# A change to a kernel

A Trainium2 kernel in raw Bass. Each change is traced through the code before it is run; then its result is given, and at the end why.

## The inputs

From the reference program:

~~~python
D_MODEL = 2048
BATCH = 1
SEQ = 256
DEPTH = 1
D_MIX = D_MODEL
D_FOURIER = D_MIX // 2
N_FOURIER_GROUPS = 4
FOURIER_GROUP = D_FOURIER // N_FOURIER_GROUPS
D_MLSTM = D_MIX - D_FOURIER
N_MLSTM_HEADS = 4
HEAD_V = D_MLSTM // N_MLSTM_HEADS
HEAD_QK = HEAD_V // 2
D_QK = N_MLSTM_HEADS * HEAD_QK
N_GATES = 4 * N_MLSTM_HEADS
D_IN = D_FOURIER + 2 * D_QK + 2 * D_MLSTM + N_GATES
CHUNK = 64
D_FF = 5632
CONV_W = 3
N_MOD = 6
EPS = 1e-6
M_INIT = -1e30
SSM_WIDTH = 1024
SSM_GROUP = 16
SSM_GROUPS = SSM_WIDTH // SSM_GROUP
SSM_STATE = 64
DT_MIN = 1e-3
DT_MAX = 1e-1
N_HEADS = 16
N_KV = 4
HEADS_PER_KV = N_HEADS // N_KV
HEAD_DIM = 64
CMP_LEN = 32
CMP_STRIDE = 16
CMP_HID = 256
SEL_BLOCK = 64
N_SEL = 16
WINDOW = 512
Q_BLOCK = 128
SEL_FORCE = 1e4
NEG_INF = -1e30
N_BUCKETS = 32
MAX_DIST = 1024
Q_COLS = N_HEADS * HEAD_DIM
KV_COLS = N_KV * HEAD_DIM
NSA_GATE_COLS = 3 * N_HEADS
IN_COLS = SSM_WIDTH + Q_COLS + 6 * KV_COLS + NSA_GATE_COLS + 2 * D_MODEL
def setup_inputs(seed=0):
    out = dict(first_inputs(seed))
    for name, value in second_inputs(seed + 1).items():
        if name != "x":
            out[name + "_2"] = value
    return out
def setup_inputs(seed=0):
    import zlib
    import numpy as np
    out = dict(_drawn_inputs(seed))
    spreads = {}
    factors = {'norm1_w': 6.776,
     'mlstm_norm_w': 8.0,
     'norm2_w': 7.417,
     'b_conv': 7.484,
     'ssm_a_re_2': 200.0,
     'cmp_pos_2': 6.415,
     'ffn2_post_g_2': 3.473,
     'ssm_a_im_2': 31.44,
     'ssm_log_dt_2': 33.72,
     'ssm_b_re_2': 43.624,
     'ssm_b_im_2': 43.52,
     'ssm_c_re_2': 43.784,
     'ssm_c_im_2': 43.64}
    for name, (base, spread) in spreads.items():
        noise = np.random.default_rng([zlib.crc32(name.encode()), seed]).standard_normal(out[name].shape)
        drawn = base * np.exp(spread * noise) if base else spread * noise
        out[name] = jnp.asarray(drawn.astype(out[name].dtype))
    for name, factor in factors.items():
        out[name] = (out[name] * factor).astype(out[name].dtype)
    return out
~~~

## The kernel

This version passes the check below. Parts that the changes do not touch are left out, as marked.

~~~python
import math
from contextlib import ExitStack
import numpy as np
import concourse.bass as bass
from concourse import mybir
F32 = mybir.dt.float32
F32R = mybir.dt.float32r
ACT = mybir.ActivationFunctionType
ALU = mybir.AluOpType
AX = mybir.AxisListType
ds = bass.ds
P = 128
T = 256
MT = T // P
D = 2048
KC = D // P
FF = 5632
FC = FF // P
# ... lines 19 to 22 left out
HALF = 1024
# ... lines 24 to 27 left out
GB_IN2 = GA_IN2 + D
# ... lines 29 to 31 left out
ST = 32
# ... lines 33 to 37 left out
    def then(self, ins):
        self.n += 1
        ins.then_inc(self.sem, 1)
        self.eng.wait_ge(self.sem, self.n)
def stream_plan():
    order = [("in_tiles", 16, 16), ("in_rows", 16, 16), ("ada2", KC, 0), ("out1", 16, 16)]
# ... lines 44 to 51 left out
    plan, unit, split = {"ada": (0, 0, ADA)}, ADA, 0
# ... lines 53 to 61 left out
def build(nc, I, out):
# ... lines 63 to 68 left out
    def sb(name, cols, dt=F32, at=None, parts=P):
        at = here[0] if at is None else at
# ... lines 71 to 80 left out
    x_nat = sb("x_nat", MT * D)
# ... lines 82 to 85 left out
    f_nat = sb("f_nat", MT * D)
    RB = here[0]
    row = sb("row", D)
    ident = sb("ident", P)
    cols = sb("cols", 6 * P)
    mod = sb("mod", 96)
    scale_cols = sb("scale_cols", 2 * KC)
    csilu = sb("csilu", KC)
    bgate = sb("bgate", 4)
    stats = sb("stats", 32)
    TT = here[0]
    turn = sb("turn", 2 * 512)
# ... lines 98 to 102 left out
    wf_row = [sb(f"wf_row{h}", HALF, at=XT + 24576 + 4096 * h) for h in range(2)]
# ... lines 104 to 129 left out
    scrap = sb("scrap", D, at=OV)
    mod_row = [sb(f"mod_row{b}", 512, at=TT + 6144 + 2048 * b) for b in range(2)]
    late_ring = [sb("late0", HALF, at=FN + 8192), sb("late1", HALF, at=OV + 41024),
                 sb("late2", HALF, at=RB + 4096), sb("late3", HALF, at=FN + 4096)]
    late_gate = [sb(f"late_f{k}", HALF, at=FN + 4096 * k) for k in range(4)]
    late_acc = [sb("acc_g1", D, at=XN), sb("acc_s2", D, at=XN + 8192), None,
                sb("acc_g2", D, at=RB)]
# ... lines 137 to 194 left out
    gates_dram = nc.dram_tensor("gates_scratch", [2, D], F32).ap()
    rev_dram = nc.dram_tensor("rev_scratch", [16, P, 384], F32).ap()
    bias_dram = nc.dram_tensor("bias_scratch", [P, 480], F32).ap()
    x_dram = nc.dram_tensor("x_scratch", [P, MT * D], F32).ap()
# ... lines 199 to 208 left out
    names = """const_in tab_in tab_ready raw_turned cols_made c_in csilu_made mod_made x_in
        ada_used mod_summed late_acc mod_turned norm_ssq norm_var norm_std norm_xhat norm_rs piece_made norm_turned norm_scaled norm_hi norm_done
# ... lines 211 to 224 left out
    S = {n: sem(n) for n in names}
# ... lines 226 to 232 left out
    def bank(b, a=0, n=512, parts=P):
        return ps[0:parts, b * 512 + a:b * 512 + a + n]
    def chunk(t, k, m=None):
        t, at = (t[0], 2 * k * T + t[1]) if isinstance(t, tuple) else (t, k * T)
        return t[:, at:at + T] if m is None else t[:, at + m * P:at + (m + 1) * P]
# ... lines 238 to 241 left out
    def turned_duo(g):
        return turn[:, g % 2 * 512:(g % 2 + 1) * 512].rearrange("p (k t) -> p k t", t=T)
# ... lines 244 to 247 left out
    C_CONV = (P, 2 * P, 3 * P)
# ... lines 249 to 251 left out
    C_CB, C_ARE = 4 * P, 4 * P + 88
# ... lines 253 to 256 left out
    NEW_AT = {4: 24, 6: 38, 8: 52}
    QUARTER_AT = {1: 0, 2: 1, 4: 2, 6: 3, 8: 4}
    X_SPAN = ((0, HALF), (HALF, 512), (HALF + 512, 512))
    def span(p, m):
        a, n = X_SPAN[p]
        return slice(m * D + a, m * D + a + n)
# ... lines 263 to 266 left out
    def _(sp):
        def load(name, body_units, n_iter, fetch):
            first, split, _ = plan[name]
            def body(i, fresh):
                for u in range(body_units):
                    moves = fetch(i, u)
                    if name == "ada":
                        if u >= SLOTS or not fresh:
                            sp.wait_ge(S["ada_used"], i * body_units + u - SLOTS + 1)
                    elif name == "in_tiles" and fresh:
                        sp.wait_ge(S["ada_used"], ADA - SLOTS + u + 1)
                    elif name == "ada2" and u < SLOTS:
                        sp.wait_ge(split_made, split - SLOTS + u + 1)
                    elif name == "ada2":
                        sp.wait_ge(S["ada_used"], ADA + 2 + u - SLOTS + 1)
                    elif name == "out1" and fresh and u < SLOTS:
                        sp.wait_ge(S["ada_used"], ADA + 2 + KC - SLOTS + u + 1)
                    elif u >= SLOTS or not fresh:
                        sp.wait_ge(split_made, split + (i * body_units + u - SLOTS + 1))
                    for dst, src in moves:
                        sp.dma_start(dst, src).then_inc(landed[u % SLOTS], 16)
            if name in ("ada", "in_tiles", "ada2", "out1"):
# ... lines 289 to 294 left out
            elif n_iter > start:
                with sp.Fori(start, n_iter) as i:
# ... lines 297 to 301 left out
        def rows(w, r0, per_half, off=0):
            view = w[r0:r0 + 2 * P * per_half, :].rearrange("(c k p) n -> c p k n", p=P, k=2)
            return lambda i, u: [(slot(u % SLOTS).rearrange("p (k n) -> p k n", k=2),
                                  view[u % per_half][:, :, ds(i * HALF + (off + u // per_half * HALF), HALF)])]
# ... lines 306 to 319 left out
        load("ada", 16, 2, lambda i, u: [(slot(u % SLOTS), ada[u][:, i * D:(i + 1) * D])])
        load("in_tiles", 4, 4, tiles(I["w_in"]))
        load("in_rows", 8, 2, rows(I["w_in"], 0, 8, off=2048))
        load("ada2", KC, 1, lambda i, u: [(slot(u % SLOTS), ada[u][:, 4 * D:5 * D])])
# ... lines 324 to 333 left out
        for x, w in enumerate(("cmp_k_w1_2", "cmp_v_w1_2")):
            view = I[w].rearrange("(h k p) n -> h p k n", p=P, k=8)
            for u in range(2):
                if x == 0:
                    sp.wait_ge(split_made, mix_split - SLOTS + 1 + u)
                else:
                    sp.wait_ge(direct_used, u + 1)
                sp.dma_start(slot_pair(u), view[u]).then_inc(landed[u], 16)
            for g in (2 * x, 2 * x + 1):
                at = mix_place(g)
                sp.wait_ge(split_made, mix_split + g - 1)
                sp.dma_start(slot_pair(at % SLOTS), column_pair(I[("ssm_glu_w1_2", "ssm_glu_w2_2")[g % 2]], g // 2)).then_inc(landed[at % SLOTS], 16)
        for g in range(4, 16):
            at = mix_place(g)
            if g < 6:
                sp.wait_ge(direct_used, g - 1)
            else:
                sp.wait_ge(split_made, mix_split + g - 3)
            sp.dma_start(slot_pair(at % SLOTS), column_pair(I[("ssm_glu_w1_2", "ssm_glu_w2_2")[g % 2]], g // 2)).then_inc(landed[at % SLOTS], 16)
        for u in range(8):
            sp.wait_ge(split_made, plan["wo"][1] + u - SLOTS + 1)
            sp.dma_start(slot_pair(u % SLOTS), column_pair(I["nsa_w_o_2"], u)).then_inc(landed[u % SLOTS], 16)
# ... lines 356 to 362 stand in the diff
    @block.gpsimd
    def _(pool):
        link = Steps(pool, pool_step)
        link.then(pool.memset(ones1[:, :], 1.0))
        link.then(pool.memset(relb[32:33, :], NEG))
        link.then(pool.memset(ones_col[:, :], 1.0))
        link.then(pool.memset(ones_sq[:, :], 1.0))
        pool.dma_start(x_nat[:, :].rearrange("p (m d) -> p m d", m=MT),
                       I["x"].rearrange("b (m p) d -> p (b m) d", p=P)).then_inc(S["x_in"], 16)
        tab = rowtab[:, :].rearrange("q (t p) -> q t p", p=P)
        def vec(name):
            return I[name].rearrange("(q p) -> q p", p=P)
        conv = I["w_conv"].rearrange("t (q p) -> t q p", p=P)
        loads = [
            (tab[0:96, 0, :], vec("b_ada")), (tab[96:112, 0, :], vec("norm1_w")),
# ... lines 378 to 386 left out
        for dst, src in loads:
# ... lines 388 to 398 left out
        for dst, src in ((dft1, "k_dft1"), (dft2, "k_dft2")):
# ... lines 400 to 402 left out
        def late_source(n):
            at = 2 * D + n // 32 * D + n % 2 * HALF
            return ada[n % 32 // 2][:, at:at + HALF]
        for n in (1, 2, 0, *range(3, 64)):
            if n >= 4:
                pool.wait_ge(S["late_acc"], n - 3)
            elif n == 0:
                pool.wait_ge(S["norm_turned"], 8)
            pool.dma_start(late_ring[n % 4][:, :], late_source(n)).then_inc(late_in[n % 4], 16)
        pool.wait_ge(S["mod_made"], 3)
        pool.dma_start(gates_dram[0].rearrange("(k p) -> p k", p=P), mod[:, 32:48]).then_inc(S["to_dram"], 16)
        pool.wait_ge(S["to_dram"], 16)
        rows_in = [0]
        def spread_row(src, at=0):
# ... lines 417 to 419 left out
            pool.dma_start(row[:, at:D], src.partition_broadcast(P)).then_inc(S["row_in"], 16)
# ... lines 421 to 423 left out
        spread_row(I["mlstm_norm_w"], D - 1024)
        pool.wait_ge(S["mod_turned"], 5)
        pool.dma_start(x_nat[:, :].rearrange("p (m d) -> p m d", m=MT),
                       I["x"].rearrange("b (m p) d -> p (b m) d", p=P)).then_inc(S["x_in"], 16)
        spread_row(gates_dram[0])
        pool.wait_ge(S["norm_turned"], 16)
# ... lines 430 to 434 left out
        pool.dma_start(gates_dram[1].rearrange("(k p) -> p k", p=P), mod[:, 80:96]).then_inc(S["to_dram"], 16)
# ... lines 436 to 438 left out
        for h in range(2):
            pool.dma_start(wf_row[h][:, :], I["norm_f_w"][h * HALF:(h + 1) * HALF].partition_broadcast(P)).then_inc(S["side_in"], 16)
# ... lines 441 to 463 left out
        pool.dma_start(x_dram, x_nat[:, :]).then_inc(S["to_dram"], 16)
# ... lines 465 to 492 left out
        for pr in range(16):
            at = slice(pr % 2 * 512, (pr % 2 + 1) * 512)
# ... lines 495 to 529 left out
        pool.dma_start(x_nat[:, :], x_dram).then_inc(S["x_in"], 16)
# ... lines 531 to 535 left out
    def rows_cols(half, m, n=0, width=HALF, swapped=False):
        at = m * HALF + n * 512
        return ps[:, ds(2048 - half * 2048 + at if swapped else half * 2048 + at, width)]
    def turn_bank(n, g):
        if n == 2:
            return (0, 1, 2, 3, 2, 3, 4, 6)[g]
        return 4 + g % 4 if n else g
# ... lines 543 to 563 left out
    def nothing(*_):
        pass
    def up_phase(eng, split, s2, s3, s1, chunks, split_down, pending=nothing, boundary=None, unroll=False,
                 middle=None, scaled=nothing, s0=nothing):
# ... lines 568 to 587 left out
        last = chunks - 2
# ... lines 589 to 612 left out
        dst = o_nat[:, :].rearrange("p (m h d) -> p h m d", m=2, d=DH)[:, h0:h0 + 4]
# ... lines 614 to 617 left out
    def head_squares(act, h):
        act.wait_ge(S["num_taken"], h + 1)
        for m in range(MT):
            if h + m:
                act.wait_ge(S["h_ssq"], 2 * h + m)
            act.activation(turn[:, 0:256], h_nat[:, m * 1024 + h * 256:m * 1024 + (h + 1) * 256], ACT.Square,
                           accum_out=stats[:, 8 + m * 4 + h:9 + m * 4 + h]).then_inc(S["h_ssq"], 1)
# ... lines 625 to 640 left out
    def _(act):
        link = Steps(act, act_step)
        act.sem_inc(S["tile_copied"], 4)
        def split(name, per_body, i, u):
            first, before, _ = plan[name]
            earlier = first // SLOTS
            act.wait_ge(landed[u % SLOTS], (earlier + u // SLOTS + 1 + i * (per_body // SLOTS)) * 16)
            act.wait_ge(split_used, before + u + 1 + i * per_body)
            act.activation(w_hi[:, u % 2 * UNIT:(u % 2 + 1) * UNIT], slot(u % SLOTS), ACT.Copy).then_inc(hi_made, 1)
# ... lines 650 to 654 left out
            act.activation(w_hi[:, g % 2 * UNIT:(g % 2 + 1) * UNIT], slot(at % SLOTS), ACT.Copy).then_inc(hi_made, 1)
        def square(part, col, count):
            if count:
                act.wait_ge(S["norm_ssq"], count)
            n = part.shape[1]
            act.activation(turn[:, 0:n] if n <= HALF else scrap[:, 0:n], part, ACT.Square,
                           accum_out=stats[:, col:col + 1]).then_inc(S["norm_ssq"], 1)
        def root(e, n=2):
            act.wait_ge(S["norm_var"], ROOT_AT[e] + 1)
            act.activation(stats[:, 20:20 + n], stats[:, 16:16 + n], ACT.Sqrt).then_inc(S["norm_std"], 1)
        def keep_root_table():
            act.activation(stats[:, 31:32], ones_col[:, :], ACT.Sqrt)
        def square_pieces(e, src, p, first=0, step=2):
            for m in range(MT):
                act.wait_ge(S["piece_made"], PIECE_AT[e] + step * p + m + 1 + first // 3)
# ... lines 670 to 684 stand in the diff
            if g >= 2:
                act.wait_ge(S["norm_done"], 8 * n + g - 1)
            half, c = turn[:, g % 2 * 512 + T:(g % 2 + 1) * 512], 2 * g + 1
            link.then(act.activation(half, bank(5 + 2 * (g % 2), 0, T), ACT.Identity, scale=scale[:, c:c + 1],
                                     bias=shift[:, c:c + 1]))
            act.wait_ge(S["norm_scaled"], 8 * n + g + 1)
            act.activation(duo(xt_hi, g), turned_duo(g), ACT.Copy).then_inc(S["norm_hi"], 1)
        def scaled_hi(n, g, gain):
            act.wait_ge(S["norm_turned"], 8 * n + g + 1)
            for k in range(2):
                c = 2 * g + k
                last = act.activation(chunk(xt_hi, c), bank(turn_bank(n, g), k * T, T), ACT.Copy,
                                      scale=cols[:, gain + c:gain + c + 1])
            last.then_inc(S["norm_hi"], 1)
        def ffn(n, boundary, after):
            conv = ffn_w[n]["conv"]
            for part, (f0, chunks) in enumerate(PARTS):
# ... lines 702 to 705 left out
                def e0(j, s):
# ... lines 707 to 711 left out
                    act.activation(turn[:, s * 512:(s + 1) * 512].rearrange("p (a t) -> p a t", t=T),
                                   pair_banks(pb, s)[:, :, 1], ACT.Copy).then_inc(S["pair_e1"], 1)
                def e1(j, s):
                    act.wait_ge(S["pair_sum"], j + (q0 + 3))
                    act.activation(conv_a[:, s * T:(s + 1) * T], turn[:, s * 512:s * 512 + T], ACT.Identity,
                                   scale=cols[:, ds(j + (C_CONV[1] + f0), 1)],
                                   bias=cols[:, ds(j + (C_CB + f0), 1)])
                    act.activation(conv_v[:, s * T:(s + 1) * T], turn[:, s * 512 + T:(s + 1) * 512], ACT.Identity,
                                   scale=cols[:, ds(j + (C_CONV[1] + FC + f0), 1)],
                                   bias=cols[:, ds(j + (C_CB + FC + f0), 1)]).then_inc(S["pair_e1"], 1)
                def e2(j, s):
                    act.wait_ge(S["pair_d1"], j + (q0 + 3))
                    src = conv_a[:, s * T:(s + 1) * T] if conv else turn[:, s * 512:s * 512 + T]
# ... lines 725 to 729 left out
                up_phase(act, lambda i, u: split(name, 4, i, u), e2, e3, e1 if conv else nothing, chunks, split_down,
                         boundary=None if part else boundary, s0=e0)
                for u in range(2, chunks):
                    split_down(u)
                    if part:
                        after(u)
        act.dma_start(conv_a[0:16, 0:P], I["c"].rearrange("b (q p) -> (b q) p", p=P)).then_inc(S["c_in"], 16)
        act.dma_start(ident[:, :], I["k_ident"]).then_inc(S["c_in"], 16)
        act.wait_ge(S["raw_turned"], 1)
        act.activation(csilu[:, :], bank(4, 0, KC), ACT.Silu).then_inc(S["csilu_made"], 1)
        act.wait_ge(S["x_in"], 16)
        act.wait_ge(S["csilu_made"], 1)
        for m in range(MT):
            square(x_nat[:, m * D:(m + 1) * D], m, m)
# ... lines 744 to 750 stand in the diff
        split("in_tiles", 4, 0, 1)
        split("in_tiles", 4, 0, 2)
        copy_tile(0, 0)
        split("in_tiles", 4, 0, 3)
        copy_tile(0, 1)
        with act.Fori(1, 4) as i:
            for u in range(4):
                split("in_tiles", 4, i, u)
                if u < 2:
                    copy_tile(i - 1, u + 2)
                else:
                    copy_tile(i, u - 2)
        for u in range(2):
            split("in_rows", 16, 0, u)
            copy_tile(3, u + 2)
        act.wait_ge(S["wg_in"], 16)
        act.wait_ge(S["norm_turned"], 8)
# ... lines 768 to 770 left out
        for u in range(2, 16):
# ... lines 772 to 779 left out
            elif u == 8:
# ... lines 781 to 783 left out
                act.activation(crow[:, :], crow[:, :], ACT.Exp, scale=-1.0).then_inc(S["f_act"], 1)
# ... lines 785 to 793 left out
        def copy_four1(g):
# ... lines 795 to 801 left out
            act.activation(fours[:, :, 1, P + 1:T], src[:, :, T - 1:P:-1], ACT.Copy,
                           scale=-1.0).then_inc(S["four1_copied"], 1)
        act.wait_ge(S["late_acc"], 64)
        for v in range(2):
            act.activation(fours[:, :, 1, v * P:v * P + 1], ones_sq[:, 0:MT].unsqueeze(2), ACT.Copy, scale=0.0)
# ... lines 807 to 818 left out
        act.activation(ecols[:, 16:32], ecols[:, 16:32], ACT.Exp, scale=-1.0).then_inc(S["f_act"], 1)
# ... lines 820 to 832 left out
        act.activation(stats[:, 16:24], stats[:, 8:16], ACT.Sqrt).then_inc(S["f_act"], 1)
# ... lines 834 to 839 left out
        for u in range(4, 16):
            split("out1", 16, 0, u)
            if u == 12:
                keep_root_table()
                square_pieces(1, x_nat, 0)
        def enter_ffn0(split):
            split(0)
            square_pieces(1, x_nat, 1)
            square_pieces(1, x_nat, 2)
            root(1)
            split(1)
            for g in range(8):
                shift_half(1, g, scale_cols[:, KC:2 * KC], mod[:, 48:64])
        def after_ffn0(u):
            if u == 14:
                square_pieces(2, x_nat, 0, 0, 4)
            elif u == 16:
                square_pieces(2, f_nat, 0, 6, 4)
# ... lines 858 to 860 left out
        def enter_ffn1(split):
            split(0)
            split(1)
            square_pieces(2, x_nat, 1, 0, 4)
            scaled_hi(2, 4, C_F1)
            scaled_hi(2, 5, C_F1)
            square_pieces(2, f_nat, 1, 6, 4)
            square_pieces(2, x_nat, 2, 0, 4)
            scaled_hi(2, 6, C_F1)
            scaled_hi(2, 7, C_F1)
            square_pieces(2, f_nat, 2, 6, 4)
            root(2, 4)
        def after_post(e):
            def after(u):
                if u == 13:
                    square_pieces(e, f_nat, 0)
                    keep_root_table()
            return after
        def post_root(e):
            square_pieces(e, f_nat, 1)
            square_pieces(e, f_nat, 2)
            root(e)
        def enter_ffn2(split):
# ... lines 884 to 888 left out
            act.wait_ge(S["piece_made"], NEW_AT[6] + 4)
            for m in range(MT):
                square(x_nat[:, m * D:m * D + HALF], 2 * m, SSQ_AT[7] + m)
            for g in range(4, 8):
                scaled_hi(4, g, C_F2)
            act.wait_ge(S["piece_made"], NEW_AT[6] + 8)
            for m in range(MT):
                square(x_nat[:, m * D + HALF:(m + 1) * D], 2 * m + 1, SSQ_AT[7] + 2 + m)
# ... lines 897 to 900 left out
        def waves(pr):
            at = slice(pr % 2 * 512, (pr % 2 + 1) * 512)
# ... lines 903 to 905 left out
            link.then(act.activation(sine[:, at], trig[:, :], ACT.Sin, scale=6.283185))
            link.then(act.activation(trig[:, :], trig[:, :], ACT.Abs))
            act.activation(cosine[:, at], trig[:, :], ACT.Sin, scale=-6.283185,
                           bias=par[:, 16 * ST:16 * ST + 1]).then_inc(S["cos_made"], 1)
# ... lines 910 to 919 left out
        def tile_out(t):
            act.wait_ge(split_used, plan["in2"][1] + t + 3)
            src = bank(TILE_BANK[t % 3], 0, T)
            if t < 28:
                last = act.activation(chunk(pt2, t), src, ACT.Copy, scale=DH ** -0.5 if 8 <= t < 16 else 1.0)
# ... lines 925 to 932 left out
        for t in range(60):
# ... lines 934 to 956 left out
            elif t == 4:
# ... lines 958 to 960 left out
                act.activation(pc(6), pc(5), ACT.Sin, scale=6.283185)
                link.then(act.activation(pc(7), pc(5), ACT.Sin, scale=3.1415925))
                act.activation(pc(7), pc(7), ACT.Square, scale=math.sqrt(2)).then_inc(S["p_act"], 1)
# ... lines 964 to 989 left out
        def glu_tanh(p):
# ... lines 991 to 993 left out
            act.activation(glu_x[:, p % 2 * 512:(p % 2 + 1) * 512], bank(7), ACT.Tanh, scale=0.5).then_inc(S["glu_e"], 1)
# ... lines 995 to 1024 left out
        for i in range(2 * NH + 1):
            if i < 2 * NH:
                act.wait_ge(S["sc_max"], i + 1)
                for m in range(MT):
                    at = slice(i % 2 * 384 + m * P, i % 2 * 384 + (m + 1) * P + m * P)
                    last = act.activation(soft[:, at], soft[:, at], ACT.Exp,
                                          bias=sm[:, 64 + 2 * i + m:65 + 2 * i + m],
# ... lines 1032 to 1055 left out
        for u in range(16):
# ... lines 1057 to 1059 left out
            if u == 11:
                square_pieces(6, f_nat, 0)
# ... lines 1062 to 1065 left out
    def _(dve):
        link = Steps(dve, dve_step)
# ... lines 1068 to 1070 left out
        def split(name, per_body, i, u):
            before = plan[name][1]
            dve.wait_ge(hi_made, before + u + 1 + i * per_body)
            part = slice(u % 2 * UNIT, (u % 2 + 1) * UNIT)
            dve.tensor_tensor(w_lo[:, part], slot(u % SLOTS), w_hi[:, part].bitcast(F32),
                              ALU.subtract).then_inc(split_made, 1)
        def split_glu(g):
            dve.wait_ge(hi_made, plan["mix"][1] + g + 1)
            part = slice(g % 2 * UNIT, (g % 2 + 1) * UNIT)
# ... lines 1080 to 1083 left out
        def total(e, groups, parts):
            dve.wait_ge(S["norm_ssq"], SSQ_AT[e] + groups * parts)
            link.then(dve.tensor_reduce(stats[:, 12:12 + groups],
                                        stats[:, 0:groups * parts].rearrange("p (a b) -> p a b", b=parts), AX.X, ALU.add))
        def mean_square():
            dve.tensor_scalar(stats[:, 16:18], stats[:, 12:14], 1.0 / D, EPS, ALU.mult, ALU.add).then_inc(S["norm_var"], 1)
        def inverse(e, n=2):
            dve.wait_ge(S["norm_std"], ROOT_AT[e] + 1)
            dve.reciprocal(stats[:, 24:24 + n], stats[:, 20:20 + n]).then_inc(S["norm_rs"], 1)
            dve.wait_ge(S["norm_rs"], ROOT_AT[e] + 1)
        def norm_scale(e):
            inverse(e)
            dve.tensor_scalar(f_nat[:, 0:D], x_nat[:, 0:D], stats[:, 24:25], None, ALU.mult).then_inc(S["norm_xhat"], 1)
        def shift_rest(n, scale, shift):
            for g in range(9):
                if g < 8:
                    dve.wait_ge(S["norm_turned"], 8 * n + g + 1)
                    if g >= 2:
                        dve.wait_ge(S["norm_done"], 8 * n + g - 1)
                    c = 2 * g
                    dve.tensor_scalar(turn[:, g % 2 * 512:g % 2 * 512 + T], bank(4 + 2 * (g % 2), 0, T), scale[:, c:c + 1],
                                      shift[:, c:c + 1], ALU.mult, ALU.add).then_inc(S["norm_scaled"], 1)
                if g:
                    dve.wait_ge(S["norm_hi"], 8 * n + g)
                    rest(duo(xt_lo, g - 1), turned_duo(g - 1), duo(xt_hi, g - 1), S["norm_done"])
        def scaled_lo(n, g, gain):
            dve.wait_ge(S["norm_hi"], 8 * n + g + 1)
            for k in range(2):
                c = 2 * g + k
                last = dve.scalar_tensor_tensor(out=chunk(xt_lo, c), in0=bank(turn_bank(n, g), k * T, T),
                                                scalar=cols[:, gain + c:gain + c + 1], in1=chunk(xt_hi, c).bitcast(F32),
                                                op0=ALU.mult, op1=ALU.subtract)
            last.then_inc(S["norm_done"], 1)
        def spread_rs(col):
            for m in range(MT):
                last = dve.tensor_scalar(diag[:, m * P:(m + 1) * P], ident[:, :], stats[:, col + m:col + m + 1], None, ALU.mult)
# ... lines 1120 to 1132 left out
        def add_gated(e, p, step=2):
            a, n = X_SPAN[p]
            for m in range(MT):
                last = dve.tensor_tensor(f_nat[:, span(p, m)], rows_of(p, m), row[:, a:a + n], ALU.mult)
            link.then(last)
            for m in range(MT):
                dve.tensor_tensor(x_nat[:, span(p, m)], x_nat[:, span(p, m)], f_nat[:, span(p, m)],
                                  ALU.add).then_inc(S["piece_made"], 1)
            dve.wait_ge(S["piece_made"], PIECE_AT[e] + step * p + 2)
        def weigh_final(p):
            a, n = X_SPAN[p]
            w = wf_row[p > 0]
            b = a % HALF
            for m in range(MT):
                dve.tensor_tensor(f_nat[:, span(p, m)], x_nat[:, span(p, m)], w[:, b:b + n],
                                  ALU.mult).then_inc(S["piece_made"], 1)
            dve.wait_ge(S["piece_made"], PIECE_AT[2] + 4 * p + 4)
        def take_post(e, p, fresh=False):
            for m in range(MT):
                dst = f_nat[:, span(p, m)]
# ... lines 1153 to 1156 left out
                ins.then_inc(S["piece_made"], 1)
            dve.wait_ge(S["piece_made"], PIECE_AT[e] + 2 * p + 2)
            if p != 1:
                dve.sem_inc(S["rows_taken"], 1)
        def weigh_post(e, p, n_rows):
            a, n = X_SPAN[p]
            dve.wait_ge(S["row_in"], 16 * n_rows)
            dve.wait_ge(S["norm_ssq"], SSQ_AT[e] + 2 * p + 2)
            for m in range(MT):
                last = dve.tensor_tensor(f_nat[:, span(p, m)], f_nat[:, span(p, m)], row[:, a:a + n], ALU.mult)
            link.then(last)
        def post_tail(e, n_rows, weight, name, fresh=False):
            for p in (1, 2):
                quarter_done(e, p, name)
                take_post(e, p, fresh)
            weigh_post(e, 1, n_rows)
            total(e, 2, 3)
            mean_square()
            weigh_post(e, 2, n_rows)
            dve.sem_inc(S["row_used"], 1)
            inverse(e)
# ... lines 1178 to 1208 stand in the diff
            def take(part, half):
                half_done(dve, f"down{n}{part}", half)
                if n == 1:
                    dve.wait_ge(S["rev_out"], 16 * (NH + 1))
                for m in range(MT):
                    dst = f_nat[:, m * D + half * HALF:m * D + (half + 1) * HALF]
                    if part == 0:
                        last = dve.tensor_copy(dst, rows_cols(half, m, swapped=True))
                    else:
                        last = dve.tensor_tensor(dst, dst, rows_cols(half, m), ALU.add)
                last.then_inc(S["rows_taken"], 1)
            for part, (f0, chunks) in enumerate(PARTS):
                name, q0 = f"up{n}{part}", n * FC + f0
                pb = PAIR_BANK[part]
# ... lines 1223 to 1225 left out
                def d0(j, s):
                    dve.wait_ge(S["pair_e1"], 2 * j + (2 * q0 + 1) if conv else j + (q0 + FC + 1))
                    dst = turn[:, s * 512:(s + 1) * 512].rearrange("p (a t) -> p a t", t=T)
                    dve.tensor_tensor(dst, dst, pair_banks(pb, s)[:, :, 0], ALU.add).then_inc(S["pair_sum"], 1)
                def d1(j, s):
                    if gating and 1 <= j <= 22:
                        late(95 + j, 1)
                    if not conv:
# ... lines 1234 to 1236 left out
                        both_tiles = turn[:, s * 512:(s + 1) * 512].rearrange("p (a t) -> p a t", t=T)
# ... lines 1238 to 1241 left out
                    for t, o in ((conv_a, 0), (conv_v, FC)):
                        a = turn[:, s * 512:s * 512 + T] if o == 0 else turn[:, s * 512 + T:(s + 1) * 512]
# ... lines 1244 to 1248 left out
                    for t, o in ((conv_a, 0), (conv_v, FC)):
                        a = turn[:, s * 512:s * 512 + T] if o == 0 else turn[:, s * 512 + T:(s + 1) * 512]
# ... lines 1251 to 1255 left out
                def d2(j, s):
                    dve.wait_ge(S["pair_e2"], j + (q0 + 1))
                    dve.wait_ge(S["hid_made"], j + (q0 + 1))
                    v = conv_v[:, s * T:(s + 1) * T] if conv else turn[:, s * 512 + T:(s + 1) * 512]
# ... lines 1260 to 1276 left out
                up_phase(dve, split_up, d2, d3, d1, chunks, split_down,
                         pending=pending if part else nothing,
                         boundary=None if part else boundary, unroll=gating,
                         middle=take_bias if n == 1 and part == 0 else None, scaled=nothing if part else scaled, s0=d0)
# ... lines 1281 to 1293 left out
        def late(first, count):
            for n in range(first, first + count):
# ... lines 1296 to 1306 left out
                weigh(late_acc[n // 32][:, h * HALF:(h + 1) * HALF], src, k).then_inc(S["late_acc"], 1)
        def take_mod(b, src, turned):
            dve.wait_ge(S["mod_turned"], turned)
            dve.tensor_tensor(mod[:, 16 * b:16 * b + 16], src, cols[:, C_ADA + 16 * b:C_ADA + 16 * b + 16],
# ... lines 1311 to 1314 left out
        def take_sum(b, src, turned):
            dve.wait_ge(S["mod_turned"], turned)
            at = slice(16 * b, 16 * b + 16)
            dve.tensor_tensor(mod[:, at].rearrange("p (j t) -> p j t", t=4), src.rearrange("p (t j) -> p j t", j=4),
                              cols[:, C_ADA + 16 * b:C_ADA + 16 * b + 16].rearrange("p (j t) -> p j t", t=4),
                              ALU.add).then_inc(S["mod_made"], 1)
        def scale_of(b):
            dve.wait_ge(S["mod_made"], 2 + 3 * b)
            link.then(dve.scalar_tensor_tensor(out=scale_cols[:, b * KC:(b + 1) * KC],
                                               in0=mod[:, 16 + 48 * b:32 + 48 * b], scalar=1.0,
                                               in1=cols[:, C_N1 + KC * b:C_N1 + KC * (b + 1)],
                                               op0=ALU.add, op1=ALU.mult))
        dve.wait_ge(S["norm_ssq"], 2)
        dve.tensor_scalar(stats[:, 16:18], stats[:, 0:2], 1.0 / D, EPS, ALU.mult, ALU.add).then_inc(S["norm_var"], 1)
        norm_scale(0)
        dve.wait_ge(S["raw_turned"], 2)
        for t, q in enumerate(TABLE_ROWS):
            last = dve.tensor_copy(cols[:, t * P:t * P + q], bank(5 + t // 4, t % 4 * P, q))
        last.then_inc(S["cols_made"], 1)
        for b in range(2):
            copy_sum(7, b, KC * (b + 1))
        dve.wait_ge(S["cols_made"], 1)
# ... lines 1337 to 1343 stand in the diff
            count = 0 if t < 2 else 3 if 6 <= t < 10 else 2
            late(piece, count)
            piece += count
        dve.memset(v_one[:, :].rearrange("p (k n) -> p k n", n=257)[:, :, 256:257], 1.0)
        def way(t, k, d):
            r = t[:, k * T:(k + 1) * T]
            return r if d == 0 else r[:, ::-1]
        igates = grow[:, :].rearrange("h (d k t) -> h k d t", d=2, k=2)[:, 0]
        fgates = grow[:, :].rearrange("h (d k t) -> h k d t", d=2, k=2)[:, 1]
        two = lambda a: a.rearrange("h (d t) -> h d t", d=2)
        for u in range(16):
            split("in_rows", 16, 0, u)
            if u < 12:
                late(32 + 2 * u, 2)
            if u == 0:
# ... lines 1359 to 1471 left out
        dve.tensor_scalar(stats[:, 8:16], stats[:, 8:16], 1.0 / DV, EPS, ALU.mult, ALU.add).then_inc(S["f_dve"], 1)
        dve.wait_ge(S["f_act"], 4)
        link.then(dve.reciprocal(stats[:, 24:32], stats[:, 16:24]))
        dve.wait_ge(S["row_in"], 16)
        for m in range(MT):
            for h in range(HEADS1):
                dst = h_nat[:, m * 1024 + h * 256:m * 1024 + (h + 1) * 256]
                last = dve.scalar_tensor_tensor(out=dst, in0=dst, scalar=stats[:, 24 + m * 4 + h:25 + m * 4 + h],
# ... lines 1480 to 1485 left out
        for g in range(4):
# ... lines 1487 to 1491 left out
            dve.tensor_copy(turn[:, g % 2 * 512:(g % 2 + 1) * 512], bank(4 + g)).then_inc(S["ym_copied"], 1)
# ... lines 1493 to 1502 left out
        def enter_ffn0(split):
# ... lines 1504 to 1515 left out
            shift_rest(1, scale_cols[:, KC:2 * KC], mod[:, 48:64])
        def after_ffn0(u):
            if u == 11:
                half_done(dve, "down01", 0)
                for m in range(MT):
                    at = span(0, m)
                    last = dve.tensor_tensor(f_nat[:, at], f_nat[:, at], rows_of(0, m), ALU.add)
                link.then(last)
                dve.sem_inc(S["rows_taken"], 1)
            elif u in (12, 14):
                dve.wait_ge(S["row_in"], 48)
                a = 0 if u == 12 else HALF
                for m in range(MT):
                    at = slice(m * D + a, m * D + a + HALF)
                    last = dve.tensor_tensor(f_nat[:, at], f_nat[:, at], row[:, a:a + HALF], ALU.mult)
                link.then(last)
            elif u == 13:
                for m in range(MT):
                    dve.tensor_tensor(x_nat[:, span(0, m)], x_nat[:, span(0, m)], f_nat[:, span(0, m)],
                                      ALU.add).then_inc(S["piece_made"], 1)
                dve.wait_ge(S["piece_made"], PIECE_AT[2] + 2)
                dve.wait_ge(S["side_in"], 48)
                weigh_final(0)
            elif u == 15:
                for m in range(MT):
                    at = slice(m * D + HALF, (m + 1) * D)
                    last = dve.tensor_tensor(x_nat[:, at], x_nat[:, at], f_nat[:, at], ALU.add)
# ... lines 1543 to 1545 left out
        def enter_ffn1(split):
# ... lines 1547 to 1558 left out
            link.then(dve.tensor_scalar(stats[:, 16:20], stats[:, 12:16], 1.0 / D, None, ALU.mult))
            link.then(dve.tensor_scalar(stats[:, 16:18], stats[:, 16:18], EPS, None, ALU.add))
            dve.scalar_tensor_tensor(out=stats[:, 18:20], in0=stats[:, 16:18], scalar=EPS, in1=stats[:, 18:20],
# ... lines 1562 to 1565 left out
        def take_ffn1():
            take_rs(1)
            for m in range(MT):
                last = dve.tensor_scalar(x_nat[:, m * D:(m + 1) * D], f_nat[:, m * D:(m + 1) * D], stats[:, 24 + m:25 + m],
# ... lines 1570 to 1618 left out
        def angle(pr):
# ... lines 1620 to 1626 left out
            for e in range(2):
                part = slice(e * T, (e + 1) * T)
# ... lines 1629 to 1652 left out
        def turn_in(pr):
            at = slice(pr % 2 * 512, (pr % 2 + 1) * 512)
# ... lines 1655 to 1688 left out
            dve.tensor_copy(swp[64:128, br * 512:(br + 1) * 512], src[0:64, :]).then_inc(S["swapped"], 1)
        def blocks(x):
            raw = (raw_k, raw_v)[x]
            for g in range(NKV):
                src = pt2[g % 2 * 64:g % 2 * 64 + 64, (16 + 2 * x + g // 2) * T:(17 + 2 * x + g // 2) * T]
                tok = src.rearrange("p (i l two) -> p two l i", l=8, two=2)
                pos = pos_t[g % 2 * 64:g % 2 * 64 + 64, :].rearrange("p (l two) -> p two l", two=2)
                for two in range(2):
                    dst = raw[two * 64:two * 64 + 64, :].rearrange("p (l c) -> p l c", c=60)
                    for lh in range(2):
                        last = dve.tensor_tensor(
                            dst[:, 8 * lh:8 * lh + 8, 15 * g:15 * g + 15], tok[:, two, :, lh:lh + 15],
                            pos[:, two, 8 * lh:8 * lh + 8].unsqueeze(2).to_broadcast([64, 8, 15]), ALU.add)
            last.then_inc(S["raw_made"], 1)
        for t in range(60):
# ... lines 1704 to 1711 stand in the diff
                mean_square()
                inverse(5)
                spread_rs(24)
                for g in range(8):
                    scaled_lo(3, g, C_MP)
            elif t < 28 and t > 1:
                split("in2", 0, 0, t)
            elif t >= 28:
                split("gg", 0, 0, t - 28)
            if t == 0:
                continue
            if t == 1:
                dve.wait_ge(S["wg_split_hi"], 2)
                dve.tensor_tensor(wg2_lo[:, :], wg_raw[:, :], wg2_hi[:, :].bitcast(F32), ALU.subtract).then_inc(S["wg_split"], 1)
# ... lines 1726 to 1854 left out
        for g in range(4):
            dve.wait_ge(S["on_hi"], g + 1)
            at = slice(g * 512, (g + 1) * 512)
# ... lines 1858 to 1870 left out
        def mixed_lo(w):
            dve.wait_ge(S["wo_hi"], w + 1)
            at = slice(w * 512, (w + 1) * 512)
# ... lines 1874 to 1891 left out
        def enter_ffn2(split):
            split(0)
            post_tail(6, 5, 1.0, "out2", True)
            new_x(6, 0)
            new_x(6, 1)
            scaled_lo(4, 0, C_F2)
            scaled_lo(4, 1, C_F2)
            split(1)
            new_x(6, 2)
            scaled_lo(4, 2, C_F2)
            scaled_lo(4, 3, C_F2)
            new_x(6, 3)
            dve.sem_inc(S["x_made"], 1)
            for g in range(4, 8):
                scaled_lo(4, g, C_F2)
            total(7, 2, 2)
            mean_square()
        def scaled_ffn2():
            inverse(7)
# ... lines 1911 to 1918 stand in the diff
        def wide_steps(dst, at, ks):
            for k in ks:
                wh, wl = (w[:, at + k * P:at + (k + 1) * P] for w in (w_hi, w_lo))
                if k == KC - 1:
                    pe.matmul(dst[:, T:2 * T], wl, chunk(xt_hi, k), start=False, stop=False)
                    last = pe.matmul(dst, wh, both(k), start=False, stop=True)
                else:
                    pe.matmul(dst, wh, both(k), start=k == 0, stop=False)
                    last = pe.matmul(dst[:, T:2 * T], wl, chunk(xt_hi, k), start=False, stop=False)
            return last
        def wide_unit(name, i, u, dst):
            pe.wait_ge(split_made, plan[name][1] + u + 1 + i * 4)
            wide_steps(dst, u % 2 * UNIT, range(KC)).then_inc(split_used, 1)
        def tile_unit(name, per_body, i, u, dst, xh=xt_hi, xl=xt_lo, k0=0, n=KC, w0=0, waits=True, done=True,
                      norm_index=None, start=True, stop=True):
# ... lines 1934 to 1936 left out
            for k in range(n):
                if norm_index is not None and k % 2 == 0:
                    pe.wait_ge(S["norm_done"], 8 * norm_index + k // 2 + 1)
# ... lines 1940 to 1956 left out
        def rows_half(name, per_half, half, u0, split0, xh=xt_hi, xl=xt_lo, swapped=False, hid_base=None,
                      units=None, ready=None, quarters=False, after=nothing):
            for c in units or range(per_half):
# ... lines 1960 to 1963 left out
                if hid_base is not None:
                    pe.wait_ge(S["hid_made"], hid_base + 2 * c + 2)
                if quarters and c == per_half - 1:
                    for n in range(2):
                        for kk in range(2):
                            k, at = 2 * c + kk, u % 2 * UNIT + kk * HALF + n * 512
# ... lines 1970 to 1977 left out
                for kk in range(2):
                    k = 2 * c + kk
                    for m in range(MT):
                        a, b = chunk(xh, k, m), chunk(xl, k, m)
                        st, en = k == 0, k == 2 * per_half - 1
                        at = u % 2 * UNIT + kk * HALF
# ... lines 1984 to 1992 left out
        def rows_phase(name, per_half, xh=xt_hi, xl=xt_lo, swapped=False, hid_base=None, ready=None, last=False,
                       after=nothing):
# ... lines 1995 to 2001 left out
            else:
                for half in range(2):
                    rows_half(name, per_half, half, half * per_half, half * per_half + before, xh, xl, swapped, hid_base,
                              ready=ready, quarters=last and half == 1, after=after if half else nothing)
        def norm(n, groups=range(8)):
# ... lines 2007 to 2010 left out
            for g in groups:
                if n == 1 and g >= 2:
                    pe.wait_ge(S["norm_hi"], 8 * n + g - 1)
                if n >= 2 and g >= 4:
                    pe.wait_ge(S["norm_done"], 8 * n + g - 3 if n > 2 else 8 * n + 4)
                src = f_nat if n in (0, 2) else x_nat
                if n == 2:
                    pe.wait_ge(S["piece_made"], PIECE_AT[2] + (4 if g < 4 else 8 if g < 6 else 12))
                elif n == 4:
                    pe.wait_ge(S["piece_made"], NEW_AT[6] + 2 * (g // 2) + 2)
                for k in range(2):
                    for m in range(MT):
# ... lines 2023 to 2025 left out
                        else:
                            dst = bank(turn_bank(n, g), k * T + m * P, P)
                        part = src[:, m * D + c * P:m * D + (c + 1) * P]
# ... lines 2029 to 2032 left out
                last.then_inc(S["norm_turned"], 1)
        def tile_part(name, u, dst, ks, norm_index, done=False):
            pe.wait_ge(split_made, plan[name][1] + u + 1)
            for k in ks:
                if k % 2 == 0:
                    pe.wait_ge(S["norm_done"], 8 * norm_index + k // 2 + 1)
# ... lines 2039 to 2041 left out
        def narrow_part(name, u, dst, ks, norm_index, done=False):
            pe.wait_ge(split_made, plan[name][1] + u + 1)
            for k in ks:
                if k % 2 == 0:
                    pe.wait_ge(S["norm_done"], 8 * norm_index + k // 2 + 1)
# ... lines 2047 to 2071 left out
        def ffn(n):
            for part, (f0, chunks) in enumerate(PARTS):
# ... lines 2074 to 2080 left out
                def first_pairs():
                    dsts = [bank(0), bank(1)]
                    pe.wait_ge(S["pair_sum"], q0 + 2)
                    if n == 1:
                        tile_part(name, 0, dsts[0], range(0, 8), 2)
                        norm(2, range(4, 6))
                        pe.wait_ge(S["norm_done"], 20)
# ... lines 2088 to 2113 left out
                rows_phase(f"down{n}{part}", chunks // 2, hid_hi, hid_lo, part == 0, q0 + 2, last=part == 1,
                           after=turn_early if n == 0 and part else nothing)
# ... lines 2116 to 2120 left out
        def weigh_unit(b, weight, unit, start, stop):
            for j in range(4):
                part = unit[j // 2] if isinstance(unit, tuple) else unit[:, j // 2 * HALF:(j // 2 + 1) * HALF]
# ... lines 2124 to 2162 left out
        with pe.Fori(0, 4) as i:
            for u in range(4):
                pe.wait_ge(S["tile_copied"], 4 * i + (u + 1))
                tile_unit("in_tiles", 4, i, u, bank(u, 0, T), norm_index=None if u else 0)
# ... lines 2167 to 2422 left out
        for m in range(MT):
            for h in range(NH):
                half = slice(h % 2 * 64, h % 2 * 64 + 64)
# ... lines 2426 to 2464 left out
        for i in range(2 * NH + 2):
            if i < 2 * NH:
# ... lines 2467 to 2471 left out
                half = slice(h % 2 * 64, h % 2 * 64 + 64)
# ... lines 2473 to 2577 left out
def declare(nc, arrays):
    I = {}
    for name, a in arrays.items():
        I[name] = nc.dram_tensor(f"in_{name}", a.shape, mybir.dt.from_np(a.dtype), kind="ExternalInput").ap()
        if name in _LAYERED:
            I[name] = I[name][0]
    return I, nc.dram_tensor("out_x", (1, T, D), F32, kind="ExternalOutput").ap()
# ... lines 2585 to 2593 left out
~~~

## The check

Each version is built for the chip and then run in the instruction-level simulator with its race detector on. The run must end, and the outputs must be finite and agree with the reference within bounds. A version can fail by a data race, a semaphore race, a deadlock, NaN or inf, wrong values, a read of memory that it has not written, or a refusal by the build. The simulator fills memory that was never written with NaN and refuses most reads of bytes that still belong to an earlier tile. The race detector takes semaphore waits and drains, with what follows from them, as order. Queue order serves between TensorE's matmuls and transposes, except in the row-tile case below; on another engine it does not order a compute instruction's write after an earlier compute instruction's read, whatever the distance. It also counts as data races, when nothing orders them, two engines on one PSUM bank and 32-partition quadrant, reads included; two matmuls from different row tiles of one tiling mode into one bank and quadrant; and two Pool instructions in which different Q7 cores both read or both write the same 16 partitions, the cores being counted from each operand's start partition. A wait on an engine's compute instruction covers its earlier compute instructions. Most reads of SBUF or PSUM bytes last written under another tensor's name are refused, padding included.

## Change 1, to the kernel above

~~~diff
--- before.py
+++ after.py
@@ -356,7 +356,7 @@
         load("out2", 8, 2, rows(I["w_out_2"], 0, 8))
         load_ffn(2)
         for q in range(4):
-            sp.wait_ge(S["piece_made"], NEW_AT[8] + 2 * q + 2)
+            sp.wait_ge(S["piece_made"], NEW_AT[8] + max(4, 2 * q + 2))
             sp.dma_start(out.rearrange("b (m p) d -> p (b m) d", p=P)[:, :, q * 512:(q + 1) * 512],
                          x_nat[:, :].rearrange("p (m d) -> p m d", m=MT)[:, :, q * 512:(q + 1) * 512]).then_inc(S["out_done"], 16)
         sp.wait_ge(S["out_done"], 64)
@@ -670,15 +670,26 @@
                 square(src[:, span(p, m)], first + 3 * m + p, SSQ_AT[e] + step * p + m + first // 3)
         def square_new(e):
             for h in range(2):
-                act.wait_ge(S["piece_made"], NEW_AT[e - 1] + 4 * h + 4)
                 for m in range(MT):
+                    act.wait_ge(S["piece_made"], NEW_AT[e - 1] + 4 * h + 2 * m + 2)
                     square(x_nat[:, m * D + h * HALF:m * D + (h + 1) * HALF], 2 * m + h, SSQ_AT[e] + 2 * h + m)
         def second_tile(e):
             act.wait_ge(S["norm_rs"], ROOT_AT[e] + 1)
             act.activation(f_nat[:, D:2 * D], x_nat[:, D:2 * D], ACT.Copy, scale=stats[:, 25:26]).then_inc(S["norm_xhat"], 1)
-        def norm_split(n):
+        def norm_split():
             for g in range(8):
-                act.wait_ge(S["norm_scaled"], 8 * n + g + 1)
+                if g % 2:
+                    act.wait_ge(S["norm_turned"], g + 1)
+                    act.wait_ge(S["norm_scaled"], 2)
+                    if g >= 2:
+                        act.wait_ge(S["norm_done"], g - 1)
+                    for k in range(2):
+                        c = 2 * g + k
+                        last = act.activation(turn[:, 512 + k * T:512 + (k + 1) * T], bank(turn_bank(0, g), k * T, T),
+                                              ACT.Identity, scale=scale_cols[:, c:c + 1], bias=mod[:, c:c + 1])
+                    link.then(last)
+                else:
+                    act.wait_ge(S["norm_scaled"], g + 2)
                 act.activation(duo(xt_hi, g), turned_duo(g), ACT.Copy).then_inc(S["norm_hi"], 1)
         def shift_half(n, g, scale, shift):
             act.wait_ge(S["norm_turned"], 8 * n + g + 1)
@@ -744,7 +755,7 @@
         root(0)
         second_tile(0)
         split("in_tiles", 4, 0, 0)
-        norm_split(0)
+        norm_split()
         def copy_tile(i, s):
             act.activation(projt[:, ds(i * 4 * T + s * T, T)], bank(s, 0, T),
                            ACT.Copy).then_inc(S["tile_copied"], 1)
@@ -1178,31 +1189,32 @@
             link.then(dve.tensor_scalar(stats[:, 28:30], stats[:, 24:26], weight, None, ALU.mult))
             if e == 6:
                 dve.wait_ge(S["x_in"], 48)
+        def new_half(e, h):
+            for m in range(MT):
+                at = slice(m * D + h * HALF, m * D + (h + 1) * HALF)
+                dve.scalar_tensor_tensor(out=x_nat[:, at], in0=f_nat[:, at], scalar=stats[:, 28 + m:29 + m],
+                                         in1=x_nat[:, at], op0=ALU.mult, op1=ALU.add).then_inc(S["piece_made"], 2)
+            dve.wait_ge(S["piece_made"], NEW_AT[e] + 4 * h + 4)
         def new_x(e, q):
             for m in range(MT):
                 at = slice(m * D + q * 512, m * D + (q + 1) * 512)
                 dve.scalar_tensor_tensor(out=x_nat[:, at], in0=f_nat[:, at], scalar=stats[:, 28 + m:29 + m],
                                          in1=x_nat[:, at], op0=ALU.mult, op1=ALU.add).then_inc(S["piece_made"], 1)
             dve.wait_ge(S["piece_made"], NEW_AT[e] + 2 * q + 2)
-        def norm_finish(n, scale, shift, between=nothing):
+        def norm_finish(scale, shift, between=nothing):
             for g in range(9):
                 between(g)
-                if g < 8:
-                    dve.wait_ge(S["norm_turned"], 8 * n + g + 1)
-                    if g >= 2:
-                        dve.wait_ge(S["norm_done"], 8 * n + g - 1)
+                if g < 8 and g % 2 == 0:
+                    dve.wait_ge(S["norm_turned"], g + 1)
+                    if g:
+                        dve.wait_ge(S["norm_done"], g - 1)
                     for k in range(2):
-                        dst = turn[:, g % 2 * 512 + k * T:g % 2 * 512 + (k + 1) * T]
-                        src = bank(turn_bank(n, g), k * T, T)
                         c = 2 * g + k
-                        if shift is None:
-                            last = dve.tensor_scalar(dst, src, scale[:, c:c + 1], None, ALU.mult)
-                        else:
-                            last = dve.tensor_scalar(dst, src, scale[:, c:c + 1],
-                                                     shift[:, c:c + 1], ALU.mult, ALU.add)
-                    last.then_inc(S["norm_scaled"], 1)
+                        last = dve.tensor_scalar(turn[:, k * T:(k + 1) * T], bank(turn_bank(0, g), k * T, T),
+                                                 scale[:, c:c + 1], shift[:, c:c + 1], ALU.mult, ALU.add)
+                    last.then_inc(S["norm_scaled"], 2)
                 if g:
-                    dve.wait_ge(S["norm_hi"], 8 * n + g)
+                    dve.wait_ge(S["norm_hi"], g)
                     rest(duo(xt_lo, g - 1), turned_duo(g - 1), duo(xt_hi, g - 1), S["norm_done"])
         def ffn(n, boundary, after, scaled=nothing, rs_ready=nothing):
             conv = ffn_w[n]["conv"]
@@ -1337,7 +1349,7 @@
         for b in range(2):
             take_sum(b, bank(7, 16 * b, 16), 2)
         scale_of(0)
-        norm_finish(0, scale_cols[:, 0:KC], mod[:, 0:16], lambda g: split("in_tiles", 4, 0, 0) if g == 2 else None)
+        norm_finish(scale_cols[:, 0:KC], mod[:, 0:16], lambda g: split("in_tiles", 4, 0, 0) if g == 2 else None)
         piece = 0
         for t in range(1, 16):
             split("in_tiles", 4, t // 4, t % 4)
@@ -1704,8 +1716,8 @@
             if t == 0:
                 split("in2", 0, 0, 0)
                 post_tail(4, 4, 0.5, "down11")
-                for q in range(4):
-                    new_x(4, q)
+                for h in range(2):
+                    new_half(4, h)
                 dve.sem_inc(S["x_made"], 1)
                 split("in2", 0, 0, 1)
                 total(5, 2, 2)
@@ -1911,8 +1923,9 @@
             spread_rs(24)
         ffn(2, enter_ffn2, after_post(8, 6, "down21"), scaled_ffn2, lambda: take_rs(2))
         post_tail(8, 6, 0.5, "down21")
-        for q in range(4):
-            new_x(8, q)
+        new_half(8, 0)
+        new_x(8, 2)
+        new_x(8, 3)
     @block.tensor
     def _(pe):
         pe.sem_inc(split_used, 2)
~~~

### Trace

1. Hunks in order.
- SP output loop: waits on `piece_made` become 56, 56, 58, 60 (`NEW_AT[8]` = 52).
- `square_new`: the wait moves inside the tile loop, with threshold `4h+2m+2`.
- `norm_split()`: ACT now also scales odd groups, from PSUM bank g into `turn[:, 512:1024]`. It touches `norm_turned`, `norm_scaled`, `norm_done` and `norm_hi`.
- The `norm_split` call loses its argument.
- `new_half` is new: two 1024-column updates of `x_nat`, each adding 2 to `piece_made`.
- `norm_finish`: DVE scales even groups only, into `turn[:, 0:512]`, adding 2 to `norm_scaled`.
- The `norm_finish` call loses its `n`.
- In-layer e=4: `new_half(4, h)` replaces four `new_x`.
- End: `new_half(8,0)`, `new_x(8,2)`, `new_x(8,3)`.

2. Output DMAs. Start value is 52. `new_half(8,0)` gives 54 (m=0) and 56 (m=1), then waits 52+0+4 = 56. `new_x(8,2)` gives 57 and 58 and waits 52+4+2 = 58. `new_x(8,3)` gives 59 and 60 and waits 60. SP q=0 and q=1 wait for 56, which is met only when columns 0..1023 of both tiles are written. q=2 waits 58 for columns 1024..1535, and q=3 waits 60 for the remainder. Every quarter is covered, and no threshold exceeds the total.

3. `new_half(4, h)`. Start is 24. h=0 gives 26 and 28, with a wait for 28. h=1 gives 30 and 32, with a wait for 24+4+4 = 32. The old four `new_x` also ended at 32, and `NEW_AT[6]` = 38 is 32 plus the six increments of the e=6 `take_post`. Later thresholds therefore do not move.
Does each wide read of `f_nat` see finished weighting? `weigh_post` for pieces 1 and 2 ends in `link.then(last)`, and the `stats[:, 28:30]` write is also linked. Both halves start after those waits. The in-place operand has the same access pattern as the output, so no shifted overlap arises.

4. `square_new(5)`. Thresholds for (h,m) are 26, 28, 30, 32. 26 is met by tile 0 half 0, 28 by tile 1 half 0, 30 by tile 0 half 1, 32 by tile 1 half 1, exactly what each `square` reads.
Could the earlier start of the first square collide? It writes `turn[:, 0:1024]` and `stats` columns 0..3. At 26 DVE has passed `post_tail`, whose `total(4, …)` read of those columns precedes the linked steps; DVE then works on `x_nat` only until `total(5, 2, 2)`, which waits for the squares.
Would a call for e=7 break, since `new_x(6, q)` still adds 1 per tile and quarter? The printed `enter_ffn2` on ACT uses its own waits, `NEW_AT[6] + 4` and `+ 8`, for `SSQ_AT[7]`. The call site for e=5 lies in left-out lines.

5. `norm_scaled` count. DVE adds 2 at g=0,2,4,6, giving 2, 4, 6, 8. ACT's even groups wait for g+2: 2, 4, 6, 8. The total 8 equals the old total, so `shift_half(1, g)` with `8*n+g+1` = 9 still lines up with `shift_rest`, which adds 1 per group. The increment sits on k=1; the k=0 write precedes it on DVE and is covered.

6. Run of the two queues.
DVE g=0: waits `norm_turned` 1, scales bank 0 into `turn[0:512]`, `norm_scaled` 2.
ACT g=0: waits 2, copies, `norm_hi` 1.
ACT g=1: waits `norm_turned` 2 and `norm_scaled` 2, scales bank 1 into `turn[512:1024]`, link, copy, `norm_hi` 2.
DVE g=1: waits `norm_hi` 1, rest of group 0, `norm_done` 1.
DVE g=2: `split("in_tiles", 4, 0, 0)` needs `hi_made` from the ACT split placed before `norm_split()`; then `norm_turned` 3, `norm_done` 1, scale, `norm_scaled` 4; then `norm_hi` 2, rest of group 1, `norm_done` 2.
ACT g=3: waits `norm_done` 2, scales bank 3, link, copy, `norm_hi` 4.
Last: ACT g=7 waits `norm_turned` 8 and `norm_done` 6; DVE at g=7 waits `norm_hi` 7 for the rest of group 6, and at g=8 waits `norm_hi` 8. Each wait points at earlier work, so no cycle forms.

7. Reuse of `turn`. Does ACT's g=3 write overtake the g=1 readers? DVE's rest of group 1 is `norm_done` 2, which ACT waits for. ACT's own earlier copy must complete before `norm_hi` 2, which that rest waited on, so the write after ACT's read is ordered through DVE as well. On the DVE side, g=2 waits `norm_done` 1, itself behind `norm_hi` 1. The ACT write-then-read of `turn` at odd g is closed by `link.then(last)`; the Trainium skill demands completion waits, not queue order, for such dependencies on VectorE, and here one is present. Before g=1, the preceding full-tile squares have n = 2048 and go to `scrap`, not `turn`.

8. Scale and bias columns on ACT. Who orders `scale_cols[:, 0:16]` and `mod[:, 0:16]`? `take_sum` increments `mod_made`, `scale_of(0)` waits `mod_made` 2 and ends in a link, and only then does DVE issue g=0. ACT's `act.wait_ge(S["norm_scaled"], 2)` is therefore behind both writers.

9. PSUM. `turn_bank(0, g)` returns g, so ACT reads banks 1, 3, 5, 7 and DVE reads 0, 2, 4, 6. The Trainium skill's PSUM page makes even two reads of one bank and quadrant by different engines a collision; parity keeps them apart. DVE's earlier reads of banks 5, 6 and 7 (table columns, sums) precede its g=0 scale, behind ACT's wait for 2.
Can TensorE overwrite bank 1 while ACT reads it? In `in_tiles`, unit 0 (bank 0) waits `norm_done` k//2+1 up to 8. `norm_done` 8 lies behind `norm_hi` 8, hence behind all ACT reads; units 1 to 3 come after. Bank 0 itself is written after `norm_done` 1, past DVE's scale of g=0. The TensorE lines between are partly left out.

10. Removed waits. DVE no longer waits `norm_turned` at odd g; ACT does, and `norm_hi` carries it to DVE. The Pool ring's wait `norm_turned` 8 is TensorE's and unchanged.

11. Legality. Identity from PSUM with `[P,1]` scale and bias into SBUF is the form `shift_half` already uses. `then_inc(…, 2)` on a compute instruction is the unusual item: the Trainium skill lists compute increments as 1, though no refusal of 2 is stated and no printed line of the previous version attaches 2 to a DVE instruction. This remains a residual build risk, not a traced failure.

12. Weighing: counts, buffers and banks all close. The riskiest new access is ACT's read of odd PSUM banks and its write to `turn[:, 512:1024]`, closed by `act.wait_ge(S["norm_done"], g - 1)` and by DVE's `norm_hi` wait. The version is expected to pass, with the increment of 2 and the left-out lines as the remaining doubt.

Verdict before the run: it passes the check (chance of passing: 86 in 100).

### Result

The version passed the check.

## Why change 1 passed

A near version failed with a data race:

~~~text
RaceCondition: Single-core race (core 0)
READ(x_nat_53) without proper synchronization with prior op WRITE(x_nat_53) which is DVE instruction #2359, but this READ is only synchronized with DVE instructions through #2358. The current op is SDMA packets on HWDGE queue of SP (qSPDynamicHW) engines 0,1,2,3,4,5,6,7,8,9,10,11,12,13,14,15 (#596 on engine 0).
[cut]
~~~

From that version to this one:

~~~diff
--- before.py
+++ after.py
@@ -357,5 +357,5 @@
         load_ffn(2)
         for q in range(4):
-            sp.wait_ge(S["piece_made"], NEW_AT[8] + 2 * q + 2)
+            sp.wait_ge(S["piece_made"], NEW_AT[8] + max(4, 2 * q + 2))
             sp.dma_start(out.rearrange("b (m p) d -> p (b m) d", p=P)[:, :, q * 512:(q + 1) * 512],
                          x_nat[:, :].rearrange("p (m d) -> p m d", m=MT)[:, :, q * 512:(q + 1) * 512]).then_inc(S["out_done"], 16)
~~~

The easiest place to break was the first output DMA. `new_half` updates one tile's 1024 columns per instruction and adds 2, so `piece_made` goes 52, 54 after tile 0 and 56 after tile 1. The q=0 DMA reads columns 0 to 511 of both tiles, because its view spans all `m`.

The near version waited `NEW_AT[8] + 2 * q + 2`, which is 54 at q=0. Tile 0's update alone meets that while tile 1's is still unordered. The message fits: a `READ(x_nat_53)` by SDMA packets on SP's queue, ordered after DVE only through #2358, while #2359 writes. Likely #2358 is the m=0 update and #2359 the m=1 update of `new_half(8, 0)`; the message does not name the source lines. At q=1 the old formula already gives 56.

`max(4, 2 * q + 2)` raises q=0 to 56 and leaves 56, 58 and 60 for the rest. The later two are met by `new_x(8, 2)` and `new_x(8, 3)`, which add 1 per tile.

The rule comes from the code's counts: a threshold must be reachable only after every write that the reader covers. In the kernel before the change, four `new_x` calls adding 1 per tile made 54 mean that both tiles' first quarter was done.

On a chip. No chip run of this version is shown, and a pass in the simulator leaves that open.

The trace in hindsight. The forecast was right. Step 2 decided it: it counted 54 and 56 for `new_half(8,0)` and showed that q=0 needs 56, the value the near version lacked. One statement in step 4 is false, though its conclusion stands: DVE does not work on `x_nat` only until `total(5, 2, 2)`, since `split("in2", 0, 0, 1)` comes between and writes `w_lo`, a different tensor from `turn` and `stats`. Recounted: `square_new(5)` waits 26, 28, 30, 32; `norm_scaled` goes 2, 4, 6, 8; ACT g=7 waits `norm_done` 6. Step 3 names only pieces 1 and 2, while half 0 reads piece 0; the later linked waits on DVE cover that piece's earlier write. The result settles step 11 for this build and simulator: an increment of 2 on a DVE instruction is accepted. Step 4's call site for e=5 and part of step 9's TensorE order rested on left-out lines; the pass raises no objection to either.

To carry over. When updates are merged so that each instruction covers more columns and adds a larger count, recompute for every waiter which write first reaches its threshold, and check that this write is the last one the waiter reads, across both tiles.
